# A change to a kernel

A Trainium2 kernel in Tile. Each change is traced through the code before it is run; then its result is given, and at the end why.

## The inputs

From the reference program:

~~~python
D_MODEL = 1024
BATCH = 1
SEQ = 256
DEPTH = 2
GRID_W = 64
CTX_LEN = 256
N_MOD = 9
D_FF = 2816
GLA_HEADS = 4
GLA_DK = 64
GLA_DV = 128
GLA_GATE_RANK = 16
GLA_TAU = 16.0
GLA_CHUNK = 64
FOURIER_GROUPS = 4
FOURIER_CH = 128
MLA_HEADS = 8
MLA_NOPE = 64
MLA_ROPE = 32
MLA_V = 64
MLA_Q_RANK = 384
MLA_KV_RANK = 256
ROPE_BASE = 10000.0
Q_BLOCK = 128
N_BRANCH = 3
BRANCH_W = 512
EPS = 1e-6
IN_SPLIT = (
    ('gla_q', GLA_HEADS * GLA_DK),
    ('gla_k', GLA_HEADS * GLA_DK),
    ('gla_v', GLA_HEADS * GLA_DV),
    ('gla_g', GLA_HEADS * GLA_DV),
    ('gla_a_f', GLA_GATE_RANK),
    ('gla_a_b', GLA_GATE_RANK),
    ('fourier', FOURIER_GROUPS * FOURIER_CH),
    ('mla_cq', MLA_Q_RANK),
    ('mla_ckv', MLA_KV_RANK),
    ('mla_kr', MLA_ROPE),
    ('gates', N_BRANCH * D_MODEL),
)
D_IN = sum(s for _, s in IN_SPLIT)
kernel_name = 'hybrid_gla_fnet_mla_macaron'
_drawn_inputs = setup_inputs
def setup_inputs(seed: int = 0) -> dict:
    key = jax.random.key(seed)
    ks = jax.random.split(key, 21)
    L, D = DEPTH, D_MODEL
    def nrm(k, shape, scale=1.0):
        return scale * jax.random.normal(k, shape, jnp.float32)
    return {
        'x': nrm(ks[0], (BATCH, SEQ, D)),
        'c': nrm(ks[1], (BATCH, D)),
        'ctx': nrm(ks[2], (BATCH, CTX_LEN, D)),
        'c_ctx': nrm(ks[3], (D,)),
        'w_mod': nrm(ks[4], (L, D, N_MOD * D), 0.5 * D ** -0.5),
        'b_mod': nrm(ks[5], (L, N_MOD * D), 0.01),
        'norm_pre': 1.0 + nrm(ks[6], (L, 3, D), 0.02),
        'norm_post': 1.0 + nrm(ks[7], (L, 3, D), 0.02),
        'ffn_w_gate': nrm(ks[8], (L, 2, D, D_FF), D ** -0.5),
        'ffn_w_up': nrm(ks[9], (L, 2, D, D_FF), D ** -0.5),
        'ffn_w_down': nrm(ks[10], (L, 2, D_FF, D), D_FF ** -0.5),
        'w_in': nrm(ks[11], (L, D, D_IN), D ** -0.5),
        'gla_w_decay': nrm(ks[12], (L, 2, GLA_GATE_RANK, GLA_HEADS * GLA_DK), GLA_GATE_RANK ** -0.5),
        'gla_b_decay': nrm(ks[13], (L, 2, GLA_HEADS * GLA_DK), 0.01),
        'gla_norm': 1.0 + nrm(ks[14], (L, GLA_DV), 0.02),
        'mla_q_norm': 1.0 + nrm(ks[15], (L, MLA_Q_RANK), 0.02),
        'mla_w_uq': nrm(ks[16], (L, MLA_Q_RANK, MLA_HEADS * (MLA_NOPE + MLA_ROPE)), MLA_Q_RANK ** -0.5),
        'mla_kv_norm': 1.0 + nrm(ks[17], (L, MLA_KV_RANK), 0.02),
        'mla_w_ukv': nrm(ks[18], (L, MLA_KV_RANK, MLA_HEADS * (MLA_NOPE + MLA_V)), MLA_KV_RANK ** -0.5),
        'w_branch': nrm(ks[19], (L, N_BRANCH, BRANCH_W, D), BRANCH_W ** -0.5),
        'w_out': nrm(ks[20], (L, D, D), D ** -0.5),
    }
def setup_inputs(seed=0):
    import zlib
    import numpy as np
    out = dict(_drawn_inputs(seed))
    spreads = {}
    factors = {'b_mod': 2.719,
     'norm_pre': 3.586,
     'norm_post': 5.411,
     'gla_b_decay': 8.0,
     'gla_norm': 8.0,
     'mla_q_norm': 8.0,
     'mla_kv_norm': 8.0}
    for name, (base, spread) in spreads.items():
        noise = np.random.default_rng([zlib.crc32(name.encode()), seed]).standard_normal(out[name].shape)
        drawn = base * np.exp(spread * noise) if base else spread * noise
        out[name] = jnp.asarray(drawn.astype(out[name].dtype))
    for name, factor in factors.items():
        out[name] = (out[name] * factor).astype(out[name].dtype)
    return out
~~~

## The kernel

This version passes the check below. Parts that the changes do not touch are left out, as marked.

~~~python
from contextlib import ExitStack
import numpy as np
import concourse.bass as bass
import concourse.tile as tile
from concourse import mybir
F32 = mybir.dt.float32
F32R = mybir.dt.float32r
U32 = mybir.dt.uint32
AF = mybir.ActivationFunctionType
ALU = mybir.AluOpType
AX = mybir.AxisListType
PSUM = bass.MemoryType.PSUM
L = 2
D = 1024
NT = 8
FM = 22
M0 = 3
EPS = 1e-6
TAU = 1.0 / 16.0
SM = 96.0 ** -0.5
# ... lines 21 to 33 stand in the diff
    def __call__(self, *a, **k):
        return self
    def __getitem__(self, _):
        return self
    def __enter__(self):
# ... lines 39 to 41 left out
class Stream:
    def __init__(self, k, order=None):
        self.k, self.order, self.dry = k, order, order is None
        self.seen = []
        self.cur = None
        if self.dry:
# ... lines 48 to 50 left out
        for u, (key, n, raw) in enumerate(order):
            ids = []
            if raw:
                ids.append(len(self.subs))
                self.subs.append((u, 0, n, True))
            else:
                h = n if n <= SUB else ((n // 128 + 1) // 2) * 128
                for o in range(0, n, h):
                    ids.append(len(self.subs))
# ... lines 60 to 65 stand in the diff
        self.split = 0
        self.parts = {}
        self.u = -1
        self.s = -1
    def _done(self, u):
# ... lines 71 to 87 stand in the diff
                if raw:
                    self.split += 1
                    moved = True
                    continue
                if self.split > self.s + SUB_AHEAD or u >= self.dma:
                    break
                t = k.c([2, n], f"w{self.split}", F32R)
                hi, lo = t[:, 0, :], t[:, 1, :]
                w = self.raw_t[u][:, o:o + n]
                nc.scalar.copy(hi, w)
                nc.vector.tensor_tensor(lo, w, hi.bitcast(F32), ALU.subtract)
# ... lines 99 to 102 left out
    def unit(self, key, n, raw=False):
# ... lines 104 to 121 left out
        hi, lo, size = self.cur
# ... lines 123 to 133 left out
class K:
    def __init__(self, nc, tc, io, order=None):
        self.nc, self.tc, self.io = nc, tc, io
        self.dry = order is None
        self.W = Stream(self, order)
    def src(self, key):
        name, idx, a, b = key
        ap = self.io[name][idx]
        return ap if a is None else ap[:, a:b]
    def pools(self, ctx):
        P = lambda **k: ctx.enter_context(self.tc.tile_pool(**k))
# ... lines 145 to 150 stand in the diff
        self.mm_p = P(name="mm", bufs=3, space=PSUM)
        self.aux_p = P(name="aux", bufs=5, space=PSUM)
    def c(self, shape, name, dt=F32):
        return self.c_p.tile([128] + list(shape), dt, tag="c", name=name)
    def rows(self, n, name, dt=F32):
        ts = [self.c([min(2, n - j), 512], f"{name}{j}", dt) for j in range(0, n, 2)]
        return [ts[j // 2][:, j % 2, :] for j in range(n)]
    def split_rows(self, n, name):
# ... lines 159 to 164 stand in the diff
        return self.v_p.tile([128, n], F32, tag=f"v{n}", name=name)
    def mm(self, name):
        return self.mm_p.tile([128, 512], F32, tag="mm", name=name)
    def aux(self, name, shape=(512,)):
        return self.aux_p.tile([128] + list(shape), F32, tag="aux", name=name)
    def setup(self):
        nc, c = self.nc, self.const
        self.cond = c.tile([128, NT, 32], F32, name="cond")
        self.cst = c.tile([128, NC_], F32, name="cst")
# ... lines 174 to 182 stand in the diff
        self.ident = self.cst[:, C_ID:C_ID + 128]
        self.ones = self.cst[:, C_ONE:C_ONE + 128]
        self.modv = [[None] * 9 for _ in range(L)]
    def setup_late(self):
        nc = self.nc
# ... lines 188 to 193 stand in the diff
            nc.scalar.activation(self.cbc[r], self.cbc[r], AF.Silu)
        self.junk = self.c([1024], "junk")
    def mod_finish(self, l, i, m, ts=slice(0, NT)):
        nc = self.nc
        n = ts.stop - ts.start
        o = V_BMOD + (l * 9 + i) * NT
        mt = m[:, ts, :]
        vb = lambda o: self.vec[:, o + ts.start:o + ts.stop].unsqueeze(2).broadcast_to([128, n, 2])
        nc.vector.tensor_tensor(mt, mt, vb(o), ALU.add)
        which, part = divmod(i, 3)
        g = (l * 3 + which) * NT
        if part == 1:
            nc.vector.scalar_tensor_tensor(mt, mt, 1.0, vb(V_PRE + g), ALU.add, ALU.mult)
        elif part == 2:
            nc.vector.scalar_tensor_tensor(mt, mt, 1.0 if which == 1 else 0.5, vb(V_POST + g), ALU.mult, ALU.mult)
    def mod_chunk(self, l, i):
        nc = self.nc
        m = self.const.tile([128, NT, 2], F32, name=f"m{l}_{i}")
# ... lines 212 to 214 left out
        for t in range(NT):
            w = self.W.unit(("wmod", (l, i, t), None, None), 1024, raw=True)
            for r in rs:
                nc.vector.scalar_tensor_tensor(w if r else self.junk, w, 1.0, self.cbc[r], ALU.mult, ALU.mult,
                                               accum_out=m[:, t, r:r + 1])
            self.W.raw_done()
            if t < NT - 1:
# ... lines 222 to 241 stand in the diff
            self.mod_finish(0, a, m2[a], slice(t, t + 1))
# ... lines 243 to 257 stand in the diff
            for m in range(M0):
# ... lines 259 to 296 stand in the diff
        for j in range(4):
# ... lines 298 to 304 stand in the diff
        A, B = self.modv[l][3 * which + 1][:, t, hf:hf + 1], self.modv[l][3 * which][:, t, hf:hf + 1]
        tmp = self.t("pnt")
        hi, lo = self.hi[t][:, sl], self.lo[t][:, sl]
        if t % 2 == 0 or t == 1:
            nc.vector.scalar_tensor_tensor(tmp, self.x[:, t, sl], A, bc, ALU.mult, ALU.mult)
            nc.scalar.activation(hi, tmp, AF.Identity, bias=B)
            nc.vector.scalar_tensor_tensor(lo, tmp, B, hi.bitcast(F32), ALU.add, ALU.subtract)
        else:
            nc.vector.tensor_tensor(tmp, self.x[:, t, sl], bc, ALU.mult)
            nc.scalar.activation(tmp, tmp, AF.Identity, bias=B, scale=A)
            nc.scalar.copy(hi, tmp)
            nc.gpsimd.tensor_tensor(lo, tmp, hi.bitcast(F32), ALU.subtract)
    def prenorm(self, l, which, hf):
        bc = self.pre_stats(hf)
        for t in range(NT):
            self.pre_tile(l, which, hf, t, bc)
    def postnorm(self, hf, out=False):
        nc = self.nc
        sl = slice(256 * hf, 256 * hf + 256)
        bc = self.rstd([q[:, sl] for q in self.ysq], 1.0 / D, "qn")
        for j in range(4):
            yj, xj = self.y[j][:, :, sl], self.x[:, 2 * j:2 * j + 2, sl]
# ... lines 327 to 330 left out
    def acc(self, ps, hi, lo, rhi, rlo, first, last):
        nc = self.nc
        nc.tensor.matmul(ps, lhsT=hi, rhs=rhi, start=first, stop=False)
        nc.tensor.matmul(ps, lhsT=hi, rhs=rlo, start=False, stop=False)
        nc.tensor.matmul(ps, lhsT=lo, rhs=rhi, start=False, stop=last)
    def dense(self, key, rhi, rlo, t0, name):
        ps = self.mm(name)
        nk = len(rhi)
        self.W.unit(key, nk * 128)
        for kt in range(nk):
            hi, lo = self.W.next()
            self.acc(ps[:, t0:512], hi, lo, rhi[kt][:, t0:512], rlo[kt][:, t0:512], kt == 0, kt == nk - 1)
        return ps
    def dense_pair(self, keys, t0, names):
        if t0:
            return [self.dense(k, self.hi, self.lo, t0, n) for k, n in zip(keys, names)]
        out, blocks = [], []
# ... lines 348 to 354 stand in the diff
                for kt, (hi, lo) in enumerate(bl):
                    self.acc(ps[:, sl], hi, lo, self.hi[kt][:, sl], self.lo[kt][:, sl], kt == 0, kt == NT - 1)
        return out
    def halves(self, t0):
        return range(t0 // 256, 2)
    def down(self, units, ahi, alo, t0, gate, name, after, tail):
# ... lines 361 to 364 left out
        first = NT - tail if t0 == 0 else NT
        last = []
        def evac(m, ps, sl, hfs, sq):
            for hf in hfs:
                s_ = slice(256 * hf, 256 * hf + 256)
                nc.scalar.activation(y[m // 2][:, m % 2, s_], ps[:, s_], AF.Copy, scale=gate[:, m, hf:hf + 1])
            nc.scalar.activation(sq[:, sl], ps[:, sl], AF.Square)
        for m in range(NT):
            blocks = []
            ps = self.mm(name) if m < first else None
            for key, size in units(m):
                self.W.unit(key, size)
                for _ in range(size // 128):
                    kt = len(blocks)
# ... lines 379 to 386 left out
            sq = self.s(name + "q")
# ... lines 388 to 395 left out
        else:
            sqs = [self.s(name + "q") for _ in last]
# ... lines 398 to 407 left out
    def ffn(self, l, i, t0, after):
        nc = self.nc
        ahi, alo = [], []
        pend = None
        def epi(m, pg, pu):
            sg = self.s("sg")
            nc.scalar.activation(sg[:, t0:512], pg[:, t0:512], AF.Silu)
            nc.vector.tensor_tensor(sg[:, t0:512], sg[:, t0:512], pu[:, t0:512], ALU.mult)
# ... lines 416 to 418 left out
            nc.scalar.copy(h[:, t0:512], sg[:, t0:512])
            nc.vector.tensor_tensor(lo[:, t0:512], sg[:, t0:512], h[:, t0:512].bitcast(F32), ALU.subtract)
            ahi.append(h)
            alo.append(lo)
        key = lambda m, w: ("wgu", (l, i, m, w), None, None)
        if (l, i) == (0, 0):
# ... lines 425 to 433 stand in the diff
            epi(m, *p)
        for m in range(len(ps), FM):
            pg = self.dense(key(m, 0), self.hi, self.lo, t0, "pg")
            yield
            pu = self.dense(key(m, 1), self.hi, self.lo, t0, "pu")
            epi(m, pg, pu)
            yield
        def units(m):
            for o, n in ((0, 1024), (1024, 896), (1920, 896)):
                yield ("wd", (l, i, m), o, o + n), n
        yield from self.down(units, ahi, alo, t0, self.modv[l][6 * i + 2], "d", after, 1)
    def mixer(self, l, ctx_out, after):
        nc = self.nc
        t0 = 0 if ctx_out else 256
        self.two = ctx_out
        W = self.W
# ... lines 450 to 453 left out
        ps, psk = self.dense_pair([("win", (l, j), None, None) for j in (X_, K_)], 0, ["zx", "zk"])
# ... lines 455 to 458 left out
        ps = self.aux("rk")
        nc.tensor.matmul(ps, lhsT=self.cst[64:128, C_R:C_R + 128], rhs=zr[64:128, :], start=True, stop=True)
# ... lines 461 to 465 left out
        for j in range(2):
# ... lines 467 to 472 left out
            yield
        vt = self.rows(4, "vt")
        pv = [self.aux(f"v{c}") for c in range(4)]
        for u in range(4):
            W.unit(("win", (l, V_ + u), None, None), 1024)
            for j in range(2):
                kt = 2 * u + j
                hi, lo = W.next(512)
                for c in range(4):
                    sl = slice(128 * c, 128 * c + 128)
                    nc.tensor.matmul(pv[c], lhsT=self.hi[kt][:, sl], rhs=hi, start=kt == 0, stop=False)
                    nc.tensor.matmul(pv[c], lhsT=self.hi[kt][:, sl], rhs=lo, start=False, stop=False)
                    nc.tensor.matmul(pv[c], lhsT=self.lo[kt][:, sl], rhs=hi, start=False, stop=kt == NT - 1)
            yield
        for c in range(4):
            (nc.scalar.copy if c % 2 else nc.vector.tensor_copy)(vt[c], pv[c])
        ya = [[], []]
        glas = []
        for pr in range(2):
            sg = self.c([2, 512], "sgl")
            for j in range(2):
                ps = zin(G_ + 2 * pr + j, t0, "zg")
                th = self.s("th")
                nc.scalar.activation(th[:, t0:512], ps[:, t0:512], AF.Tanh, scale=0.5)
                nc.vector.scalar_tensor_tensor(sg[:, j, t0:512], th[:, t0:512], 1.0, ps[:, t0:512], ALU.add, ALU.mult)
                yield
            glas.append(self.gla(l, t0, pr, dec[pr], kq[pr], vt, sg, ya))
        for g in glas:
            self.add_chain(g)
        def normed(idx, n, tt, nv, name):
            z = self.rows(n, name + "z")
            accq = None
            for j in range(n):
                ps = zin(idx + j, tt, name)
                nc.scalar.copy(z[j][:, tt:512], ps[:, tt:512])
                sq = self.s(name + "q")
# ... lines 509 to 511 left out
                else:
                    nc.gpsimd.tensor_tensor(accq[:, tt:512], accq[:, tt:512], sq[:, tt:512], ALU.add)
                yield
            rows = self.rows(2 * n, name, F32R)
            out = [rows[:n], rows[n:]]
            for hf in self.halves(tt):
                sl = slice(256 * hf, 256 * hf + 256)
                bc = self.rstd([accq[:, sl]], 1.0 / (128 * n), name)
                for j in range(n):
                    tmp = self.t(name + "t")
                    nc.vector.scalar_tensor_tensor(tmp, z[j][:, sl], self.vec[:, nv + j:nv + j + 1], bc, ALU.mult, ALU.mult)
                    nc.scalar.copy(out[0][j][:, sl], tmp)
                    nc.vector.tensor_tensor(out[1][j][:, sl], tmp, out[0][j][:, sl].bitcast(F32), ALU.subtract)
            self.ret = out
        yield from normed(CKV_, 2, 0, V_KVN + 2 * l, "ckv")
# ... lines 527 to 534 stand in the diff
            nc.scalar.copy(zf[j // 2][:, j % 2, t0:512], ps[:, t0:512])
            yield
        yb = [[], []]
        four = self.fourier(t0, zf, yb)
        self.add_chain(four)
        kk = []
        W.unit(("wukn", (l,), None, None), 1024)
        for p in range(4):
            ps = self.mm("kn")
            for kt in range(2):
                hi, lo = W.next()
                self.acc(ps, hi, lo, ckv[0][kt], ckv[1][kt], kt == 0, kt == 1)
            e, o = self.rows(2, f"kk{p}")
            nc.scalar.copy(e[0:64, :], ps[0:64, :])
# ... lines 549 to 552 left out
        vm = self.rows(4, "vm")
        W.unit(("wukv", (l,), None, None), 1024)
        pv = [self.aux(f"vm{c}") for c in range(4)]
        for kt in range(2):
            hi, lo = W.next(512)
            for c in range(4):
                sl = slice(128 * c, 128 * c + 128)
                nc.tensor.matmul(pv[c], lhsT=ckv[0][kt][:, sl], rhs=hi, start=kt == 0, stop=False)
                nc.tensor.matmul(pv[c], lhsT=ckv[0][kt][:, sl], rhs=lo, start=False, stop=False)
                nc.tensor.matmul(pv[c], lhsT=ckv[1][kt][:, sl], rhs=hi, start=False, stop=kt == 1)
        for c in range(4):
            (nc.scalar.copy if c % 2 else nc.vector.tensor_copy)(vm[c], pv[c])
        yield
        yc = [[], []]
        pend = None
        for p in range(4):
            qs = self.rows(2, "q")
            for hh in range(2):
                ps = self.dense(("wuq", (l, 2 * p + hh), None, None), cq[0], cq[1], t0, "uq")
                nc.vector.tensor_tensor(qs[hh][:, t0:512], ps[:, t0:512], tabq[:, hh, t0:512], ALU.mult)
                yield
            for hf in self.halves(t0):
                for hh in range(2):
                    for qt in range(2):
                        new = (p, hf, hh, qt, self.scores(p, hf, hh, qt, qs[hh], kk))
                        if pend:
                            self.values(*pend, vm, yc)
                        pend = new
# ... lines 581 to 586 stand in the diff
            th = []
            for b in range(3):
                ps = zin(GA_ + 8 * b + m, t0, "ga")
                x = self.s("tg")
                nc.scalar.activation(x[:, t0:512], ps[:, t0:512], AF.Tanh, scale=0.5)
                th.append(x)
                yield
            for b in range(3):
                ps = self.mm("br")
                for kt in range(4):
                    if (4 * b + kt) % 6 == 0:
                        o = 128 * (4 * b + kt)
                        W.unit(("wbr", (l, m), o, o + 768), 768)
                    hi, lo = W.next()
                    self.acc(ps[:, t0:512], hi, lo, ys[b][0][kt][:, t0:512], ys[b][1][kt][:, t0:512], kt == 0, kt == 3)
                nc.vector.scalar_tensor_tensor(th[b][:, t0:512], th[b][:, t0:512], 1.0, ps[:, t0:512], ALU.add, ALU.mult)
                if b:
                    (nc.gpsimd if b == 1 else nc.vector).tensor_tensor(th[0][:, t0:512], th[0][:, t0:512], th[b][:, t0:512], ALU.add)
            mh, ml = mhi[m][:, t0:512], mlo[m][:, t0:512]
            nc.scalar.activation(mh, th[0][:, t0:512], AF.Copy, scale=0.5)
            nc.vector.scalar_tensor_tensor(ml, th[0][:, t0:512], 0.5, mh.bitcast(F32), ALU.mult, ALU.subtract)
# ... lines 608 to 614 stand in the diff
        cgs = [self.c([2, 512], f"cg{pr}") for pr in range(2)]
        for pr in range(2):
            for d in range(2):
                ps = self.aux("zd")
                nc.tensor.matmul(ps, lhsT=self.wdec[32 * d:32 * d + 16, l, 128 * pr:128 * pr + 128],
                                 rhs=zx[32 * d:32 * d + 16, :], start=True, stop=True)
                o = V_BDEC + (l * 2 + d) * 2 + pr
                bd = self.vec[:, o:o + 1]
                e, mz = self.s("e"), cgs[pr][:, d, :]
                nc.scalar.activation(e, ps, AF.Abs, bias=bd)
                nc.vector.tensor_scalar(mz, ps, bd, 0.0, ALU.add, ALU.min)
                work.append((pr, d, e, mz))
        for pr, d, e, mz in work:
            nc.scalar.activation(e, e, AF.Exp, scale=-1.0)
        for pr, d, e, mz in work:
            nc.scalar.activation(e, e, AF.Ln, bias=self.ones[:, 0:1])
        for pr, d, e, mz in work:
# ... lines 632 to 638 left out
        for pr in range(2):
# ... lines 640 to 654 left out
    def gla(self, l, t0, pr, dec, kq, vt, sg, ya):
# ... lines 656 to 675 left out
        for d in range(2):
            ps = self.aux("u")
            for i, c in enumerate(ORDER[d]):
                for hh in range(2):
                    h = 2 * pr + hh
                    nc.tensor.matmul(ps[64 * hh:64 * hh + 64, 128 * i:128 * i + 128],
                                     lhsT=ktt[:, d, 128 * i + 64 * hh:128 * i + 64 * hh + 64],
                                     rhs=vt[c][:, 128 * h:128 * h + 128], start=True, stop=True)
            nc.scalar.copy(st[:, d, 0:128], ps[:, 0:128])
            for i in (1, 2):
                c = ORDER[d][i]
                nc.vector.scalar_tensor_tensor(st[:, d, 128 * i:128 * i + 128], st[:, d, 128 * i - 128:128 * i],
                                               et[:, 4 * d + c:4 * d + c + 1], ps[:, 128 * i:128 * i + 128], ALU.mult, ALU.add)
        yield
        where = ({1: 0, 2: 1, 3: 2}, {0: 0, 3: 1, 2: 2})
        n = 512 - t0
        nch = n // 128
        sl = slice(t0, 512)
        big = [self.aux(f"big{hh}")[:, 0:n].rearrange("p (c t) -> p c t", t=128) for hh in range(2)]
        A = self.c([2, nch, 128], "A")
# ... lines 696 to 702 stand in the diff
                cm, gm = cv[0][:, :, 0, B - 1:B].broadcast_to([128, nb, B]), cv[1][:, :, 1, 0:1].broadcast_to([128, nb, B])
                nc.vector.tensor_tensor(fa[1][:, :, 1, :], cv[0][:, :, 1, :], cm, ALU.subtract)
                nc.vector.tensor_tensor(fa[1][:, :, 0, :], cv[1][:, :, 0, :], gm, ALU.subtract)
                if B > 1:
                    nc.vector.tensor_tensor(fa[0][:, :, 0, :], cm, cv[0][:, :, 0, :], ALU.subtract)
                    nc.vector.tensor_tensor(fa[0][:, :, 1, :], gm, cv[1][:, :, 1, :], ALU.subtract)
                    nc.scalar.activation(f, f, AF.Exp, scale=TAU)
                    kl = f[:, 0]
                    nc.gpsimd.tensor_tensor(kl, kl, k[:, sl], ALU.mult)
# ... lines 712 to 715 left out
                nc.vector.tensor_tensor(ql, ql, q[:, sl], ALU.mult)
# ... lines 717 to 734 left out
            else:
                dl = [self.aux(f"dl{hh}")[:, 0:32 * nch].rearrange("p (c t) -> p c t", t=32) for hh in range(2)]
                for c in range(nch):
                    for hh in range(2):
                        r = 64 * hh
                        for i in range(4):
                            s_ = slice(128 * c + 32 * i, 128 * c + 32 * i + 32)
# ... lines 742 to 756 left out
        for hh in range(2):
            h, r = 2 * pr + hh, 64 * hh
            po = self.aux("go")[:, 0:n].rearrange("p (c e) -> p c e", e=128)
# ... lines 760 to 769 left out
            sq = self.s("osq", (nch, 128))
            nc.scalar.activation(sq, po, AF.Square)
            ss, v4, r4 = self.v("ss", nch), self.v("v4", nch), self.v("r4", nch)
            nc.vector.tensor_reduce(ss, sq, AX.X, ALU.add)
            nc.vector.tensor_scalar(v4, ss, 1.0 / 128.0, EPS, ALU.mult, ALU.add)
            nc.gpsimd.tensor_tensor(r4, v4, self.cst[:, C_MH:C_MH + nch], ALU.pow)
            on = self.s("on", (nch, 128))
            nc.vector.tensor_tensor(on, po, r4.unsqueeze(2).broadcast_to([128, nch, 128]), ALU.mult)
            yield
            pt = self.aux("got")
            for c_ in range(nch):
                nc.tensor.transpose(pt[:, 128 * c_:128 * c_ + 128], on[:, c_, :], self.ident)
            fo = self.s("gf", (n,))
            nc.vector.scalar_tensor_tensor(fo, pt[:, 0:n], self.gnh[:, l:l + 1], sg[:, hh, sl], ALU.mult, ALU.mult)
            if hh == 0:
                yt = [self.c([2, 512], "ya" + w, F32R) for w in "hl"]
                for w in range(2):
                    ya[w] += [yt[w][:, j, :] for j in range(2)]
            nc.scalar.copy(yt[0][:, hh, sl], fo)
            nc.gpsimd.tensor_tensor(yt[1][:, hh, sl], fo, yt[0][:, hh, sl].bitcast(F32), ALU.subtract)
# ... lines 790 to 821 stand in the diff
        n = 256 + 256 * hf
        sc = self.aux("sc")[:, 0:n]
        o = 256 * hf + 128 * qt
        nc.tensor.matmul(sc, lhsT=q[:, o:o + 128], rhs=kk[p][hh][:, 0:n], start=True, stop=True)
        mx, nb = self.v("mx", 1), self.v("nb", 1)
        nc.vector.tensor_reduce(mx, sc, AX.X, ALU.max)
        nc.vector.tensor_scalar(nb, mx, -SM, None, ALU.mult)
        pr = self.s("pr")
        rs, rr = self.v("rs", 1), self.v("rr", 1)
        nc.scalar.activation(pr[:, 0:n], sc, AF.Exp, bias=nb, scale=SM, accum_out=rs)
        nc.vector.reciprocal(rr, rs)
        nc.vector.tensor_scalar(pr[:, 0:n], pr[:, 0:n], rr, None, ALU.mult)
        return pr
    def values(self, p, hf, hh, qt, pr, vm, yc):
        nc = self.nc
        nk = 2 + 2 * hf
        h = 2 * p + hh
        if hh == 0 and qt == 0:
            self.po = self.aux("ao", (4, 128))
            if p % 2 == 0 and hf == (0 if self.two else 1):
                self.yct = [self.c([2, 512], "yc" + w, F32R) for w in "hl"]
                for w in range(2):
                    yc[w] += [self.yct[w][:, j, :] for j in range(2)]
        po = self.po[:, 0:2]
        pt = self.aux("pt", (4, 128))
        for i in range(nk):
            nc.tensor.transpose(pt[:, i, :], pr[:, 128 * i:128 * i + 128], self.ident)
        px = self.s("px", (4, 128))
        (nc.scalar.copy if qt else nc.vector.tensor_copy)(px[:, 0:nk], pt[:, 0:nk])
        for i in range(nk):
            nc.tensor.matmul(po[64 * hh:64 * hh + 64, qt, :], lhsT=vm[i][:, 64 * h:64 * h + 64], rhs=px[:, i, :],
                             start=i == 0, stop=i == nk - 1)
        if hh == 1 and qt == 1:
            sl = slice(256 * hf, 256 * hf + 256)
            hi, lo = yc[0][p][:, sl], yc[1][p][:, sl]
            po = po.rearrange("p a b -> p (a b)")
            nc.scalar.copy(hi, po)
            nc.vector.tensor_tensor(lo, po, hi.bitcast(F32), ALU.subtract)
    def add_chain(self, g):
        self.chains.append(g)
    def drain(self, g):
        if g in self.chains:
            for _ in g:
                pass
            self.chains.remove(g)
    def run(self, main, per=1, mods=True):
        for _ in main:
            for _ in range(per):
                if self.chains:
                    g = self.chains[0]
                    if next(g, self) is self:
                        self.chains.remove(g)
            if mods and self.mods:
                if next(self.mods[0], self) is self:
                    self.mods.pop(0)
        for g in list(self.chains):
            self.drain(g)
    def program(self):
        self.chains = []
        self.mods = []
        self.setup()
        phases = [(l, w) for l in range(L) for w in range(3)]
        for n, (l, which) in enumerate(phases):
            last = l == L - 1
            t0 = 256 if last and which == 2 else 0
            nxt = phases[n + 1] if n + 1 < len(phases) else None
            fresh = [True]
            def after(hf):
                self.postnorm(hf, nxt is None)
                if nxt:
# ... lines 892 to 894 left out
                    self.prenorm(*nxt, hf)
            if which == 1:
                self.run(self.mixer(l, not last, after), PER, False)
            else:
                self.run(self.ffn(l, which // 2, t0, after))
def emit(nc, tc, io):
# ... lines 901 to 903 left out
    order = k.W.seen
# ... lines 905 to 908 left out
def _tables():
    f = np.float32
    cst = np.zeros((128, NC_), f)
# ... lines 912 to 915 left out
    s, t = np.arange(128)[:, None] % 32, np.arange(32)[None]
    for j, B in enumerate((4, 2, 1)):
        cst[:, C_MASK + 32 * j:C_MASK + 32 * j + 32] = (s // (2 * B) == t // (2 * B)) & (s // B != t // B)
    cst[:, C_MASK + 96:C_MASK + 128] = s == t
    cst[:, C_MASK + 128:C_MASK + 160] = s // 16 == t // 16
    cst[:, C_MH:C_MH + 4] = -0.5
    cst[:, C_32] = 1 / 32
    n = np.arange(256)
    inv = f(10000.0) ** (-np.arange(0, 16, 2, dtype=f) / f(16))
    ang_r = (n // 64).astype(f)[:, None] * inv
    ang_c = (n % 64).astype(f)[:, None] * inv
    cos = np.concatenate([np.cos(ang_r)] * 2 + [np.cos(ang_c)] * 2, 1).T
    sin = np.concatenate([-np.sin(ang_r), np.sin(ang_r), -np.sin(ang_c), np.sin(ang_c)], 1).T
    tabq = np.ones((128, 2, 512), f)
    for j, r in ((0, 64), (1, 0)):
# ... lines 931 to 945 stand in the diff
    return np.ascontiguousarray(w[:, cols].reshape(k, 128, -1, 128).transpose(2, 1, 0, 3)).reshape(-1, 128, k * 128)
def _perm():
    j = np.arange(32)
    return j // 16 * 16 + (j % 16 + 8) % 16
def layouts(i):
    f = np.float32
    o = {}
    xt = np.concatenate([i["ctx"][0], i["x"][0]], 0).T
    o["x"] = np.ascontiguousarray(xt.reshape(NT, 128, 512).transpose(1, 0, 2))
    cond = np.zeros((128, NT, 32), f)
    cond[:, :, 0] = i["c_ctx"].reshape(NT, 128).T
    cond[:, :, 1] = i["c"][0].reshape(NT, 128).T
    o["cond"] = cond
    o["crow"] = np.ascontiguousarray(np.stack([i["c_ctx"].reshape(D), i["c"].reshape(D)]))
# ... lines 960 to 987 left out
    for l in range(L):
# ... lines 989 to 993 left out
        for at, c0, n in ((K_, 256, 1), (K_ + 1, 0, 1), (K_ + 2, 384, 1), (K_ + 3, 128, 1), (G_, 1024, 4), (CKV_, 2464, 2), (CQ_, 2080, 3), (FO_, 1568, 4), (GA_, 2752, 24)):
# ... lines 995 to 998 left out
        for h in range(8):
            nope, rope = q[:, h, :64], q[:, h, 64:]
            part = [nope, rope, rope[:, pm]] if h % 2 == 0 else [rope, rope[:, pm], nope]
# ... lines 1002 to 1015 left out
def kernel(**inputs):
# ... lines 1017 to 1020 left out
    io = {k: nc.dram_tensor(k, v.shape, mybir.dt.from_np(v.dtype), kind="ExternalInput").ap() for k, v in arrays.items()}
    io["out"] = nc.dram_tensor("out", (128, NT, 256), F32, kind="ExternalOutput").ap()
# ... lines 1023 to 1027 left out
~~~

## The check

Each version is built for the chip and then run in the instruction-level simulator with its race detector on. The run must end, and the outputs must be finite and agree with the reference within bounds. A version can fail by a data race, a semaphore race, a deadlock, NaN or inf, wrong values, a read of memory that it has not written, or a refusal by the build. The simulator fills memory that was never written with NaN and refuses most reads of bytes that still belong to an earlier tile. Tile gives a tile its slot at its first write; tiles of one tag take their slots in the order in which the code first writes them, while other ready work may be reordered; a deadlock over slots is found when the kernel is built.

## Change 1, to the kernel above

~~~diff
--- before.py
+++ after.py
@@ -21,13 +21,16 @@
 UNIT = 1024
 SUB = 512
 RAW_BUFS = 4
-C_BUFS = 40
-SUB_AHEAD = 7
+FIRST_BUFS = 4
+C_BUFS = 37
+SUB_AHEAD = 9
 PER = 4
 V_PRE, V_POST, V_BMOD, V_GLAN, V_QN, V_KVN, V_BDEC, NV = 0, 48, 96, 240, 242, 248, 252, 260
 C_ID, C_ONE, C_R, C_MASK, C_MH, C_32, NC_ = 0, 128, 256, 384, 544, 548, 549
 X_, K_, V_, G_, CKV_, CQ_, FO_, GA_ = 0, 1, 5, 9, 13, 15, 18, 22
 ORDER = ((0, 1, 2), (1, 0, 3))
+DFT = (0, 128, 256, 385, 512, 641)
+N_DFT = DFT[-1]
 class _Nil:
     def __getattr__(self, _):
         return self
@@ -60,6 +63,7 @@
                     self.subs.append((u, o, min(h, n - o), False))
             self.unit_subs.append(ids)
         self.dma = 0
+        self.held = [], []
         self.raw_t = {}
         self.left = [len(s) for s in self.unit_subs]
         self.done_units = 0
@@ -71,17 +75,28 @@
         self.left[u] -= 1
         if self.left[u] == 0:
             self.raw_t.pop(u)
+    def load(self):
+        k = self.k
+        if self.dry:
+            return
+        key, n, _ = self.order[self.dma]
+        first = key[0] == "wm0"
+        t = k.c([n], f"raw{self.dma}") if first else k.raw_p.tile([128, n], F32, tag="raw", name=f"raw{self.dma}")
+        self.held[first].append(self.dma)
+        k.nc.sync.dma_start(t, k.src(key))
+        self.raw_t[self.dma] = t
+        self.dma += 1
     def pump(self):
         k, nc = self.k, self.k.nc
         moved = True
         while moved:
             moved = False
-            while self.dma < len(self.order) and (self.dma < RAW_BUFS or self.left[self.dma - RAW_BUFS] == 0):
-                key, n, _ = self.order[self.dma]
-                t = k.raw_p.tile([128, n], F32, tag="raw", name=f"raw{self.dma}")
-                nc.sync.dma_start(t, k.src(key))
-                self.raw_t[self.dma] = t
-                self.dma += 1
+            while self.dma < len(self.order):
+                first = self.order[self.dma][0][0] == "wm0"
+                n = FIRST_BUFS if first else RAW_BUFS
+                if len(self.held[first]) >= n and self.left[self.held[first][-n]]:
+                    break
+                self.load()
                 moved = True
             while self.split < len(self.subs):
                 u, o, n, raw = self.subs[self.split]
@@ -145,6 +160,7 @@
         self.const = P(name="const", bufs=1)
         self.raw_p = P(name="raw", bufs=RAW_BUFS)
         self.c_p = P(name="c", bufs=C_BUFS)
+        self.f_p = P(name="f", bufs=3)
         self.s_p = P(name="s", bufs=7)
         self.t_p = P(name="t", bufs=3)
         self.v_p = P(name="v", bufs=6)
@@ -159,6 +175,8 @@
         return [self.rows(n, name + w, F32R) for w in "hl"]
     def s(self, name, shape=(512,), dt=F32):
         return self.s_p.tile([128] + list(shape), dt, tag="s", name=name)
+    def f(self, name, shape):
+        return self.f_p.tile([128] + list(shape), F32, tag="f", name=name)
     def t(self, name, n=256):
         return self.t_p.tile([128, n], F32, tag="t", name=name)
     def v(self, name, n):
@@ -174,9 +192,9 @@
         self.vec = c.tile([128, NV], F32, name="vec")
         self.wdec = c.tile([48, 2, 256], F32, name="wdec")
         self.x = c.tile([128, NT, 512], F32, name="x")
+        nc.scalar.dma_start(self.cond, self.io["cond"])
         for j in range(4):
             nc.sync.dma_start(self.x[:, 2 * j:2 * j + 2, :], self.io["x"][:, 2 * j:2 * j + 2, :])
-        nc.scalar.dma_start(self.cond, self.io["cond"])
         nc.scalar.dma_start(self.cst, self.io["cst"])
         nc.scalar.dma_start(self.vec, self.io["vec"])
         nc.scalar.activation(self.cond, self.cond, AF.Silu)
@@ -188,6 +206,9 @@
         nc.scalar.dma_start(self.wdec, self.io["wdec"])
         self.gnh = self.const.tile([128, L], F32, name="gnh")
         nc.vector.tensor_scalar(self.gnh, self.vec[:, V_GLAN:V_GLAN + L], 0.5, None, ALU.mult)
+        self.cond_rows()
+    def cond_rows(self):
+        nc = self.nc
         self.cbc = [self.c([1024], f"cbc{r}") for r in range(2)]
         for r in range(2):
             nc.scalar.dma_start(self.cbc[r], self.io["crow"][r:r + 1, :].broadcast_to([128, 1024]))
@@ -222,20 +243,20 @@
                 yield
         self.mod_finish(l, i, m)
         self.modv[l][i] = m
-    def first_mod(self, t, m2):
-        nc = self.nc
-        ps = self.aux("mod")
+    def first_mod(self, t, m2, ps):
+        nc = self.nc
+        ps = ps[:, 64 * t:64 * t + 64]
         for u in range(2):
             w = self.W.unit(("wm0", (t, u), None, None), 1024, raw=True)
             for k4 in range(4):
                 kt = 4 * u + k4
                 for g in range(4):
                     o = 256 * k4 + 64 * g
-                    nc.tensor.matmul(ps[32 * g:32 * g + 32, 0:64], lhsT=self.cond[:, kt, :], rhs=w[:, o:o + 64],
+                    nc.tensor.matmul(ps[32 * g:32 * g + 32, :], lhsT=self.cond[:, kt, :], rhs=w[:, o:o + 64],
                                      start=kt == 0, stop=kt == NT - 1)
             self.W.raw_done()
         tr = self.t("modt", 64)
-        nc.vector.transpose(tr, ps[:, 0:64])
+        nc.vector.transpose(tr, ps)
         tr = tr.rearrange("p (a r) -> p a r", r=32)
         for a in range(2):
             nc.vector.tensor_copy(m2[a][:, t, :], tr[:, a, 0:2])
@@ -243,15 +264,25 @@
     def start(self):
         nc = self.nc
         self.new_h("h00")
-        bc = self.aux("bc0")
-        for hf in range(2):
-            self.pre_stats(hf, bc[:, 256 * hf:256 * hf + 256])
+        mps = self.aux("mod")
         m2 = [self.const.tile([128, NT, 2], F32, name=f"m0_{a}") for a in range(2)]
         self.modv[0][0:2] = m2
+        sqs = []
+        for j in range(4):
+            sq, xj = self.c([2, 512], "xsq"), self.x[:, 2 * j:2 * j + 2, :]
+            if j % 2:
+                nc.vector.tensor_tensor(sq, xj, xj, ALU.mult)
+            else:
+                nc.scalar.activation(sq, xj, AF.Square)
+            sqs += [sq[:, 0, :], sq[:, 1, :]]
+        tot = self.sums(sqs, "pn", 512)
+        self.first_mod(0, m2, mps)
+        bc = self.rstd_of(tot, 1.0 / D, "pn")
         pg = [self.mm("pg") for _ in range(M0)]
         pu = [self.aux("pu") for _ in range(M0)]
         for t in range(NT):
-            self.first_mod(t, m2)
+            if t:
+                self.first_mod(t, m2, mps)
             for hf in range(2):
                 self.pre_tile(0, 0, hf, t, bc[:, 256 * hf:256 * hf + 256])
             self.W.unit(("wgu0", (t,), None, None), M0 * 256)
@@ -259,38 +290,43 @@
                 for p in (pg[m], pu[m]):
                     hi, lo = self.W.next()
                     self.acc(p, hi, lo, self.hi[t], self.lo[t], t == 0, t == NT - 1)
-            if t == 1:
+            if t == 3:
                 self.setup_late()
         return list(zip(pg, pu))
-    def rstd(self, sqs, invd, name, bc=None):
+    def rstd(self, sqs, invd, name):
+        return self.rstd_of(self.sums(sqs, name), invd, name)
+    def sums(self, sqs, name, n=256):
         nc = self.nc
         col = self.ones[:, 0:1]
         if len(sqs) == NT:
             gps = self.aux(name + "g")
             for j in range(NT):
                 g = 32 * (j % 4)
-                nc.tensor.matmul(gps[g:g + 32, 0:256], lhsT=self.ones[:, 0:32], rhs=sqs[j], start=j < 4, stop=j >= 4)
-            part = self.t(name + "s")
-            nc.vector.tensor_copy(part, gps[:, 0:256])
+                nc.tensor.matmul(gps[g:g + 32, 0:n], lhsT=self.ones[:, 0:32], rhs=sqs[j], start=j < 4, stop=j >= 4)
+            part = self.t(name + "s") if n == 256 else self.s(name + "s")
+            nc.vector.tensor_copy(part, gps[:, 0:n])
             sqs, col = [part], self.cst[:, C_32:C_32 + 1]
         cps = self.aux(name + "c")
-        for c in range(2):
+        for c in range(n // 128):
             for i, sq in enumerate(sqs):
                 nc.tensor.matmul(cps[:, c:c + 1], lhsT=sq[:, 128 * c:128 * c + 128], rhs=col,
                                  start=i == 0, stop=i == len(sqs) - 1)
-        v = self.v(name + "v", 2)
-        nc.vector.tensor_scalar(v, cps[:, 0:2], invd, EPS, ALU.mult, ALU.add)
-        r = self.v(name + "r", 2)
-        nc.gpsimd.tensor_tensor(r, v, self.cst[:, C_MH:C_MH + 2], ALU.pow)
-        if bc is None:
-            bc = self.aux(name + "b")[:, 0:256]
-        for c in range(2):
+        return cps[:, 0:n // 128]
+    def rstd_of(self, sums, invd, name):
+        nc = self.nc
+        nb = sums.shape[1] if not self.dry else 0
+        v = self.v(name + "v", nb)
+        nc.vector.tensor_scalar(v, sums, invd, EPS, ALU.mult, ALU.add)
+        r = self.v(name + "r", nb)
+        nc.gpsimd.tensor_tensor(r, v, self.cst[:, C_MH:C_MH + nb], ALU.pow)
+        bc = self.aux(name + "b")
+        for c in range(nb):
             nc.tensor.matmul(bc[:, 128 * c:128 * c + 128], lhsT=r[:, c:c + 1].broadcast_to([128, 128]), rhs=self.ident,
                              start=True, stop=True)
-        return bc
+        return bc[:, 0:128 * nb]
     def new_h(self, name):
         self.hi, self.lo = self.split_rows(NT, name)
-    def pre_stats(self, hf, bc=None):
+    def pre_stats(self, hf):
         nc = self.nc
         sl = slice(256 * hf, 256 * hf + 256)
         sqs = []
@@ -298,7 +334,7 @@
             sq = self.s("xsq", (2, 256))
             nc.scalar.activation(sq, self.x[:, 2 * j:2 * j + 2, sl], AF.Square)
             sqs += [sq[:, 0, :], sq[:, 1, :]]
-        return self.rstd(sqs, 1.0 / D, "pn", bc)
+        return self.rstd(sqs[::-1], 1.0 / D, "pn")
     def pre_tile(self, l, which, hf, t, bc):
         nc = self.nc
         sl = slice(256 * hf, 256 * hf + 256)
@@ -348,7 +384,7 @@
         for key, n in zip(keys, names):
             self.W.unit(key, 1024)
             blocks.append([self.W.next() for _ in range(NT)])
-            out.append(self.mm(n))
+            out.append((self.aux if len(out) % 2 and len(keys) > 3 else self.mm)(n))
         for hf in range(2):
             sl = slice(256 * hf, 256 * hf + 256)
             for ps, bl in zip(out, blocks):
@@ -425,9 +461,11 @@
             ps = self.start()
             self.mods = [self.mod_chunk(a, b) for a in range(L) for b in range(9) if (a, b) > (0, 1)]
         else:
+            if self.mods:
+                self.cond_rows()
             ps = []
-            for m in range(0, 2, 2 if t0 else 1):
-                ms = range(2) if t0 else [m]
+            for m in range(0, 2, 2):
+                ms = range(2)
                 p = self.dense_pair([key(m_, w) for m_ in ms for w in range(2)], t0, ["pg", "pu"] * len(ms))
                 ps += [(p[j], p[j + 1]) for j in range(0, len(p), 2)]
         for m, p in enumerate(ps):
@@ -527,8 +565,6 @@
         ckv = self.ret
         yield from normed(CQ_, 3, t0, V_QN + 3 * l, "cq")
         cq = self.ret
-        for g in glas:
-            self.drain(g)
         zf = [self.c([2, 512], "zf") for _ in range(2)]
         for j in range(4):
             ps = zin(FO_ + j, t0, "zf")
@@ -581,6 +617,8 @@
                         yield
         self.values(*pend, vm, yc)
         self.drain(four)
+        for g in glas:
+            self.drain(g)
         mhi, mlo = self.split_rows(NT, "m")
         ys = [ya, yb, yc]
         for m in range(NT):
@@ -608,7 +646,7 @@
             yield
         def units(m):
             yield ("wout", (l, m), None, None), 1024
-        yield from self.down(units, mhi, mlo, t0, self.modv[l][5], "o", after, 2)
+        yield from self.down(units, mhi, mlo, t0, self.modv[l][5], "o", after, 3)
     def decays(self, l, zx):
         nc = self.nc
         work = []
@@ -696,7 +734,7 @@
         dm = self.s("dm", (2, nch, 32))
         for lv, B in enumerate((64, 32, 16, 8, 4, 2, 1, 0)):
             if B:
-                f = self.c([2, n], "f")
+                f = self.f("f", (2, n))
                 nb = n // (2 * B)
                 fa = [f[:, w].rearrange("p (n two b) -> p n two b", two=2, b=B) for w in range(2)]
                 cv = [cg[:, d, sl].rearrange("p (n two b) -> p n two b", two=2, b=B) for d in range(2)]
@@ -790,32 +828,45 @@
             yield
     def fourier(self, t0, zf, yb):
         nc = self.nc
-        cc = self.c([256], "dftc")
-        tn = self.c([2, 2, 256], "dftn")
-        nc.scalar.dma_start(cc, self.io["dft"][:, 0:256])
-        nc.scalar.dma_start(tn, self.io["dft"][:, 256:1280])
+        tab = self.c([N_DFT], "dft")
+        nc.scalar.dma_start(tab, self.io["dft"])
+        cc, sc, cn, sn, alt = (tab[:, a:b] for a, b in zip(DFT, DFT[1:]))
         for g2 in range(2):
             yt = [self.c([2, 512], "yb" + w, F32R) for w in "hl"]
             for w in range(2):
                 yb[w] += [yt[w][:, j, :] for j in range(2)]
             for hf in self.halves(t0):
-                P = self.c([2, 2, 256], "fP")
+                sl = slice(256 * hf, 256 * hf + 256)
+                x = zf[g2][:, :, sl]
+                X = self.f("fX", (2, 2, 128))
+                for w, op in enumerate((ALU.add, ALU.subtract)):
+                    nc.vector.tensor_tensor(X[:, w, :, 1:128], x[:, :, 1:128], x[:, :, 255:128:-1], op)
+                nc.vector.tensor_copy(X[:, :, :, 0:1], x[:, :, 0:1].unsqueeze(1).broadcast_to([128, 2, 2, 1]))
+                ps = self.aux("f1", (2, 2, 128))
+                for w, tb in enumerate((cc, sc)):
+                    for g in range(2):
+                        nc.tensor.matmul(ps[:, w, g, :], lhsT=X[:, w, g, :], rhs=tb, start=True, stop=True)
+                pq = self.aux("fq")
+                nc.tensor.matmul(pq[:, 0:2], lhsT=cc, rhs=x[:, :, 128], start=True, stop=True)
+                P = self.f("fP", (2, 2, 128))
+                nc.scalar.copy(P, ps)
+                q = self.v("fq", 2)
+                nc.vector.tensor_copy(q, pq[:, 0:2])
+                yield
+                ps = self.aux("f2", (2, 256))
+                e = self.s("fe", (2, 129))
                 for g in range(2):
-                    ps = self.aux("f1", (2, 256))
-                    for n in range(2):
-                        s_ = slice(256 * hf + 128 * n, 256 * hf + 128 * n + 128)
-                        nc.tensor.matmul(ps[:, n, :], lhsT=zf[g2][:, g, s_], rhs=cc, start=True, stop=True)
-                    (nc.scalar.copy if g % 2 else nc.vector.tensor_copy)(P[:, g], ps)
-                yield
-                sl = slice(256 * hf, 256 * hf + 256)
-                ps = self.aux("f2", (2, 256))
+                    nc.tensor.matmul(ps[:, g, 0:129], lhsT=P[:, 0, g, :], rhs=cn, start=True, stop=True)
+                    nc.tensor.matmul(ps[:, g, 129:256], lhsT=P[:, 1, g, :], rhs=sn, start=True, stop=True)
                 for g in range(2):
-                    for i, (n, w) in enumerate(((0, 0), (1, 0), (0, 1), (1, 1))):
-                        nc.tensor.matmul(ps[:, g, :], lhsT=P[:, g, n, 128 * w:128 * w + 128], rhs=tn[:, w, n, :],
-                                         start=i == 0, stop=i == 3)
+                    nc.vector.scalar_tensor_tensor(e[:, g, :], alt, q[:, g:g + 1], ps[:, g, 0:129], ALU.mult, ALU.add)
+                y = self.s("fy", (2, 256))
+                nc.vector.tensor_tensor(y[:, :, 1:128], e[:, :, 1:128], ps[:, :, 129:256], ALU.add)
+                nc.vector.tensor_tensor(y[:, :, 255:128:-1], e[:, :, 1:128], ps[:, :, 129:256], ALU.subtract)
+                nc.vector.tensor_copy(y[:, :, 0:129:128], e[:, :, 0:129:128])
                 hi, lo = yt[0][:, :, sl], yt[1][:, :, sl]
-                nc.scalar.copy(hi, ps)
-                nc.vector.tensor_tensor(lo, ps, hi.bitcast(F32), ALU.subtract)
+                nc.scalar.copy(hi, y)
+                nc.gpsimd.tensor_tensor(lo, y, hi.bitcast(F32), ALU.subtract)
                 yield
     def scores(self, p, hf, hh, qt, q, kk):
         nc = self.nc
@@ -931,15 +982,12 @@
         tabq[r:r + 32, j, 256:] = cos
         tabq[r + 32:r + 64, j, 256:] = sin
         tabq[r + 32:r + 64, j, :256] = 0
-    dft = np.zeros((128, 1280), f)
     c = np.arange(128)
     a = 2 * np.pi * (np.outer(c, c) % 128) / 128
+    b = 2 * np.pi * (np.outer(c, np.arange(129)) % 256) / 256
     sc = 1 / np.sqrt(128.0)
-    dft[:, 0:128], dft[:, 128:256] = np.cos(a) * sc, np.sin(a) * sc
-    for j in range(2):
-        a = 2 * np.pi * (np.outer(c + 128 * j, n) % 256) / 256
-        dft[:, 256 + 256 * j:512 + 256 * j] = np.cos(a) / 16
-        dft[:, 768 + 256 * j:1024 + 256 * j] = -np.sin(a) / 16
+    alt = np.broadcast_to((-1.0) ** np.arange(129), (128, 129))
+    dft = np.concatenate([np.cos(a) * sc, np.sin(a) * sc, np.cos(b) / 16, -np.sin(b)[:, 1:128] / 16, alt / 16], 1).astype(f)
     return cst, tabq, dft
 def _blocks(w, cols):
     k = w.shape[0] // 128
~~~

### Trace

1. Hunks in order.
- Constants: `FIRST_BUFS` 4, `C_BUFS` 40→37, `SUB_AHEAD` 7→9, `DFT` offsets, `N_DFT` 641.
- `held`, `load`, `pump`: `wm0` units land in tag "c", others in "raw".
- Pool `f_p`, 3 bufs, tag "f".
- `setup`: `cond` DMA earlier. `setup_late` moves from t=1 to t=3; `cond_rows` split out.
- `first_mod`: one aux tile `mps`, 64 columns per t.
- `start`: squares in "c", `sums` at n=512, `rstd_of`; aux order changes.
- `pre_stats`: `sqs[::-1]`.
- `dense_pair`: odd outputs from aux for four keys.
- `ffn`: `cond_rows` again; one four-key `dense_pair`.
- `mixer`: gla drain moved after attention; `down` tail 2→3.
- `gla`: `f` from tag "f".
- `fourier` and the `dft` table: folded DFT.

2. `load`/`pump`. `held[False]` lists raw units; a load stops while `left[held[first][-4]]` is non-zero. Unit 0..3 load freely, the fifth needs the first finished: at most 4 raw tiles for 4 slots. `wm0` tiles are `c([1024])` F32, 4 KiB, the tag size. Up to 4 raw plus 4 `wm0` are outstanding. Closed by the `break` line.

3. `first_mod` in one bank. `mps` is [128,512]; t=0 uses columns 0:64, t=3 192:256, t=7 448:512. Does `start=kt == 0` damage earlier t? The Trainium skill (PSUM — Partial Sum Buffer) states the first matmul clears bits, not data, over bank × quadrants written. Each g writes its own quadrant; group t−1 finished at kt=7 before group t starts, as matmuls complete in program order. Tile orders `nc.vector.transpose(tr, ps)` against later writes to the same tile. No fault.

4. Aux slots in `start`, 5 slots, by first write. `sums`: "png" (1), "pnc" (2). `first_mod(0)`: `mps` (3). `rstd_of`: `bc` (4). "png" frees after `tensor_copy(part, ...)`, "pnc" after `tensor_scalar(v, ...)`. `pu[0..2]` then take the fifth slot and the two freed ones. Live through the loop: `mps`, `bc`, three `pu` = 5; `first_mod` takes no further aux tile. It fits exactly.

5. `sums` at n=512: `gps[g:g+32, 0:512]` is one bank; j=0..3 start each quadrant, j=4..7 add. All 128 partitions are written; each tile total appears 32 times, and the column 1/32 undoes that. `cps[:, 0:4]`, single-matmul groups. `C_MH:C_MH+4` holds −0.5 for nb=4. `bc` gets 4×128 columns. `sqs[::-1]` only reorders a sum. Sound.

6. `setup_late` at t=3: `cbc`, `junk`, `gnh`, `wdec` are used by `mod_chunk` and the mixer, all traced after `start()` returns. `cond_rows` at `if self.mods:` rebinds `cbc` to freshly loaded and Silu'd tiles; `mod_chunk` reads `self.cbc[r]` per trip, so a suspended chunk sees equal values. `junk` is allocated again inside it. The old tiles free at their last earlier use.

7. Four-key `dense_pair`, t0=0. `len(out)` = 0,1,2,3 gives mm, aux, mm, aux: 2 of 3 mm, 2 of 5 aux. The mixer call has 2 keys, unaffected. For t0=256 the early return runs four `dense` on mm as in the old `range(0, 2, 2)` path; `epi` follows only after all four. The trace: pg0, pu0, pg1 hold 3 slots, pu1 needs pg0 released by the Silu of `epi(0)`, which needs only pg0 and an "s" tile; Tile can schedule it. Within one tile, hf=0 completes before hf=1's start clears bits; data stays.

8. "c" slots in that call. All four units are taken before any matmul: 8 subs live, plus look-ahead up to `s + SUB_AHEAD`, at most 9 more, plus 8 for `hi`/`lo`, plus 3 for `cbc`/`junk`, plus leftover `y`. About 28 to 32 against 37. Look-ahead tiles that must queue are not needed until the matmuls free the 8. The largest load is in `down` after FFN: 22 for `ahi`/`alo`, `y`, 8 new `h`, subs. The allocation lines of `down` and `epi` are left out; the total cannot be formed.

9. "c" in the mixer with the later drain. Chains advance at 4 steps per main yield, `chains[0]` first, from `add_chain(glas)`. Main yields before attention: 2 + 3 in `normed`, 4 for `zf`, 1 after `vm`, then many in attention. Each gla has about 25 steps, so both end in roughly 13 yields, past where the old drain stood. `four` queues behind them. `drain(four)` then `drain(g)` precede the read of `ya`. `f` moving out of "c" lowers the peak by which `C_BUFS` fell. Space: −3×4 KiB, +3 × `[2,512]` f32 = 12 KiB: net zero.

10. Aux while gla overlaps main code. `big[0..1]` stay live across yields; the `pv` block allocates four `vm{c}` tiles with no yield. If a gla is midway there: 2 + 4 = 6 against 5 slots. The question is whether that blocks. First writes: kt=0 writes pv0..pv3, kt=1 finishes them. pv3 would need a slot; pv0 frees only after kt=1 and its copy. pv0's kt=1 matmuls do not depend on pv3, so Tile may run ready work ahead: pv0 finishes, is copied, and releases. The kt=0 weights stay in "c" meanwhile. At that point 9 yields × 4 = 36 chain steps have run; whether `big` is live depends on gla's yields, which are left out. In attention `ao` is long-lived, `sc` and `pt` are short: with `big`×2 or `dl`×2 three slots would remain for them, again only if gla lasts that long.

11. `down` tail 3: `first` = 5. `sqs = [self.s(...) for _ in last]` grows to 3 of 7; three PSUM tiles for the tail fit 3 mm or 5 aux. The deciding lines are left out.

12. Tag "f": `X` frees after the f1 matmuls, `P` after f2, gla's `f` per level. Fourier runs after the glas in chain order; at most 2 or 3 live.

13. Fourier values. Table widths 128+128+129+127+129 = 641, matching `DFT`. Output is y[k,m] = Σ_n C_n[m]cos(2πnk/256) − S_n[m]sin(2πnk/256). Fold: n and 256−n give `X[0]` = x_n + x_{256−n}, `X[1]` = difference; `255:128:-1` has 127 elements, 255..129, paired with 1..127. Column 0 gets x_0 in both; the `sn` row 0 is zero. n=128 contributes (−1)^k·q/16 with q = `cc`ᵀx_128, on partitions m, matching `ps` partitions. `e` covers k=0..128; y[k] = e+o, y[256−k] = e−o for k=1..127; k=0,128 copied. All 256 columns are written.

14. Fourier legality. Each VectorE op has at most one PSUM tensor input, `q` is copied to SBUF first. `gpsimd.tensor_tensor(lo, y, hi...)` is SBUF only. Groups in f1/f2 are single matmuls in one bank, 512 columns. `X` writes use three free dims at most. The Trainium skill (VectorE: DVE Perf Modes) treats step −1 as a valid access; `tensor_tensor` has no two-port mode, and `y` does not overlap `e`. The `pq` matmul reads 2 columns, stride 512, and only `pq[:, 0:2]` is read back.

15. Weighing. No printed line gives a certain fault. Possible ones, in order: a slot deadlock on "c" at 37 or aux in step 10, then a refusal of the reversed slices. The riskiest new access is the shared `mps` bank with five live aux tiles, closed by "png" and "pnc" freeing before `pu` is first written. The forecast is a pass.

Verdict before the run: it passes the check (chance of passing: 66 in 100).

### Result

The version deadlocked.

~~~text
DeadlockException: Deadlock detected!
Tile raw238_8323 (needed by I-8324, InstDMACopy from kernel.py::86) is waiting for a slot of tag 'raw' of pool 'raw' (bufs=4); all of that tag's slots are held by raw234_7906, raw235_7943, raw236_7951, raw237_7959.
Tile xsq_8086 (needed by I-8087, InstActivation from kernel.py::335) is waiting for a slot of tag 's' of pool 's' (bufs=7); all of that tag's slots are held by oq_7784, oq_7964, oq_7965, oq_7966, xsq_8080, xsq_8082, xsq_8084.
If the tiles on a line above must be live at the same time, raise bufs= for their tag or give some of them another tag.
  line 1071, in kernel: with tile.TileContext(nc) as tc:
~~~

## Trying a fix

The message shows pool `s` (bufs=7) full: four `oq` tiles and `xsq_8080`, `xsq_8082`, `xsq_8084`; `xsq_8086`, written at line 335, gets no slot. The `raw` line likely only follows. With tail 3, `sqs = [self.s(...) for _ in last]` makes three tail squares; the fourth `oq` is likely an accumulated one. `postnorm` slices `self.ysq` for both halves, so they outlive `prenorm` of half 0. That leaves three slots. `pre_stats` writes four `xsq`, and `sqs[::-1]`, new here, makes the first matmul of `sums` read the fourth, so none of the first three can free: 4 + 4 = 8 against 7. One repair is to free an `xsq` before the fourth is written. Forward order does so without space and keeps tail 3. `start` already sums forward.

~~~diff
--- before.py
+++ after.py
@@ -335,5 +335,5 @@
             nc.scalar.activation(sq, self.x[:, 2 * j:2 * j + 2, sl], AF.Square)
             sqs += [sq[:, 0, :], sq[:, 1, :]]
-        return self.rstd(sqs[::-1], 1.0 / D, "pn")
+        return self.rstd(sqs, 1.0 / D, "pn")
     def pre_tile(self, l, which, hf, t, bc):
         nc = self.nc
~~~

The j=0 and j=1 matmuls now read only the first `xsq`, which then gives its slot to the fourth: four `oq` plus three live `xsq` make 7 of 7. No space is added, and the sum changes only its order. There is no spare slot, so an `s` tile in a left-out line of `postnorm` could block again, and a later tight count on `c` or aux may have been hidden. The fault itself should be gone. Chance of passing: 76 in 100.

The patched version passed the check.

The run confirms that forward order alone ends the slot deadlock, with tail 3 and seven `s` buffers kept; it was not run on a chip. It cures the fault for the check and gives up only the reversed order in `pre_stats`. That the fourth `oq` tile is an accumulated one, and that the `raw` line only follows, stay guesses at left-out lines. Tail 2 or an eighth buffer would be other places to mend; neither was run.

## Why change 1 failed

The deciding rule is the check's own: tiles of one tag are first written in code order, so a tile without a slot also holds back every later one of its tag. It waits until one of the tiles that hold the slots is released. Where every one of those releases depends on the waiting tile, none can happen.

Before the change two things protected these lines. Forward order let the first square tile free after matmuls j=0 and j=1, and tail 2 held one tile fewer across `after`. The run shows that the first protection is enough with tail 3.

On a chip. The build stops while the instructions are being ordered, so no program exists and nothing reaches a chip.

The trace in hindsight. Step 5 said "`sqs[::-1]` only reorders a sum. Sound." It checked the value, not the lifetimes.

Step 11 said `sqs` "grows to 3 of 7" and counted those three alone. The printed `after` runs `postnorm(hf)` and then `prenorm(*nxt, hf)`, so four `xsq` join the three: a full tag. The printed `sq = self.s(name + "q")` in the loop over m is the likely eighth. Its exact lifetime is in lines left out, but zero margin was visible.

The two hunks were never added together. Step 15 therefore looked for a deadlock on "c" and aux, which the message does not name. The patched version passed with `C_BUFS` at 37, the shared `mps` bank and the reversed slices in `fourier` all unchanged.

To carry over. When a change lengthens a list of tiles held across a callback, or reverses the order in which a matmul chain consumes tiles, add up every tile of that tag live inside the callback against `bufs`. Then check whether the first consumer needs the tile that is allocated last.
